# A change to a kernel

A Trainium2 kernel in raw Bass. Each change is traced through the code before it is run; then its result is given, and at the end why.

## The inputs

From the reference program:

~~~python
D_MODEL = 1024
BATCH = 1
SEQ = 512
DEPTH = 2
HEAD_DIM = 64
CONV_CH = D_MODEL // 4
CONV_WIDTH = 31
ATT_WIDTH = 3 * D_MODEL // 8
N_ATT_HEADS = ATT_WIDTH // HEAD_DIM
DILATION_PAIRS = ((128, 1), (512, 4), (2048, 16))
ATT_BLOCK = 128
ALIBI_MAX_EXP = 8.0
MASK_VALUE = -1e30
REC_WIDTH = 3 * D_MODEL // 8
REC_KEY_DIM = 64
REC_VAL_DIM = 64
N_REC_HEADS = REC_WIDTH // REC_VAL_DIM
REC_KEY_WIDTH = N_REC_HEADS * REC_KEY_DIM
REC_CHUNK = 64
F_TINY = 1e-30
MIX_WIDTH = CONV_CH + ATT_WIDTH + REC_WIDTH
IN_SPLITS = (CONV_CH, CONV_CH, ATT_WIDTH, ATT_WIDTH, ATT_WIDTH,
             REC_KEY_WIDTH, REC_KEY_WIDTH, REC_KEY_WIDTH, REC_WIDTH, REC_WIDTH)
IN_COLS = sum(IN_SPLITS)
D_FF = ((8 * D_MODEL // 3 + 127) // 128) * 128
FFN_CONV_WIDTH = 3
N_MOD = 6
EPS = 1e-6
BLOCK = 128
ROPE_THETA = 10000.0
A_HEADS = 8
IDX_HEADS = 4
IDX_DIM = 64
TOPK_MAX = 256
B_Q_HEADS = 8
B_KV_HEADS = 2
WINDOW = 128
C_HEADS = 8
A_WIDTH = A_HEADS * HEAD_DIM
def setup_inputs(seed=0):
    out = dict(first_inputs(seed))
    for name, value in second_inputs(seed + 1).items():
        if name != "x":
            out[name + "_2"] = value
    return out
def setup_inputs(seed=0):
    import zlib
    import numpy as np
    out = dict(_drawn_inputs(seed))
    spreads = {}
    factors = {'norm1_w': 3.764,
     'conv_a_b': 8.0,
     'ln_a_w': 7.316,
     'ln_a_b': 8.0,
     'lb_gamma': 4.841,
     'rec_norm_w': 6.353,
     'norm_g_2': 8.0,
     'b_ada_2': 7.24,
     'sinks_2': 8.0,
     'w_br_a_2': 3.764,
     'w_br_b_2': 3.755}
    for name, (base, spread) in spreads.items():
        noise = np.random.default_rng([zlib.crc32(name.encode()), seed]).standard_normal(out[name].shape)
        drawn = base * np.exp(spread * noise) if base else spread * noise
        out[name] = __import__('jax').numpy.asarray(drawn.astype(out[name].dtype))
    for name, factor in factors.items():
        out[name] = (out[name] * factor).astype(out[name].dtype)
    return out
~~~

## The kernel

This version passes the check below. Parts that the changes do not touch are left out, as marked.

~~~python
from contextlib import ExitStack
import numpy as np
import concourse.bass as bass
from concourse import mybir
F32 = mybir.dt.float32
F32R = mybir.dt.float32r
U8 = mybir.dt.uint8
ALU = mybir.AluOpType
ACT = mybir.ActivationFunctionType
S = 512
D = 1024
KD = 8
NT = 4
# ... lines 14 to 27 left out
C_ID, C_ONE, C_BLK, C_ROT, C_NTRI, C_NONE, C_CAUS, C_SWA, C_COS, C_SIN = (
    0, 128, 256, 384, 512, 640, 768, 896, 1152, 1664)
C_W = 2176
# ... lines 31 to 39 left out
class Tally:
# ... lines 41 to 45 left out
    def up(self, name, *events, by=1):
        if name not in self.sems:
            self.sems[name] = self.ctx.enter_context(self.nc.semaphore(name))
            self.n[name] = 0
        self.n[name] += by
        if not self.real:
            for event in events:
                self.table[event] = (self.sems[name], self.n[name])
        return self.sems[name], by
    def up16(self, name, *events):
        return self.up(name, *events, by=16)
    def at(self, *event):
        return self.table[event] if self.real else (None, 0)
    def last(self, name):
        return (self.sems[name], self.n[name]) if self.real and name in self.sems else (None, 0)
class Go:
    def __init__(self, e):
        self.e, self.seen = e, {}
    def wait_ge(self, sem, value):
        if sem is not None and value > self.seen.get(sem.name, 0):
            self.seen[sem.name] = value
            self.e.wait_ge(sem, value)
class Quiet:
# ... lines 69 to 72 left out
    affine_select = dma_start = then_inc = wait_ge = preload_act_table_set = tensor_reduce = nothing
class Memory:
    def __init__(self, nc, ctx):
        base = (nc.sbuf_base + 31) // 32 * 32
        top = nc.sbuf_usable_end // 32 * 32
        at = [base]
        def sb(name, shape, dt=F32):
            t = nc.alloc_sbuf_tensor_at(name, shape, dt, offset=at[0])
# ... lines 81 to 86 stand in the diff
        self.xT = sb("xT", [128, KD, S])
        self.hh = sb("hh", [128, KD, S], F32R)
        self.hl = sb("hl", [128, KD, S], F32R)
# ... lines 90 to 97 left out
        self.small = sb("small", [128, 64])
        self.adaacc = [sb(f"adaacc{i}", [128, 256]) for i in range(2)]
        self.nrm = sb("nrm", [128, 2, 512])
# ... lines 101 to 114 stand in the diff
        self.onec = self.small[:, 61:62]
        self.stage = [sb(f"stage{i}", [128, 2048]) for i in range(8)]
        self.mst = sb("mstage", [128, 896])
        at[0] = work
# ... lines 119 to 138 left out
        at[0] = work
# ... lines 140 to 142 left out
        self.uv = [sb(f"uv{i}", [128, 512]) for i in range(3)]
        at[0] = work
        self.cq = sb("cq", [128, 4, 512])
        self.merged = nc.alloc_sbuf_tensor_at("merged", [128, 8, 512], F32, offset=at[0])
        self.ck = sb("ck", [128, 4, 512])
        self.cv = sb("cv", [128, 4, 512])
# ... lines 149 to 155 stand in the diff
        self.sel = sb("sel", [128, 1152])
        again = at[0]
        self.iq = sb("iq", [128, 2, 512])
        self.ik = sb("ik", [128, 512])
        then = at[0]
        at[0] = again
        self.bk = sb("bk", [128, 2, 512])
        self.bv = sb("bv", [128, 4, 128])
        at[0] = max(then, at[0])
# ... lines 165 to 173 left out
COST = {
# ... lines 175 to 179 left out
    "rl": (("PE", 1.0, True), ("DVE", 2.1, True)), "ro": (("PE", 2.0, True), ("ACT", 0.6, True)),
    "rn": (("PE", 0.9, True), ("ACT", 1.3, True), ("DVE", 1.5, True)), "cv": (("DVE", 3.1, True),),
    "ln1": (("PE", 1.7, True), ("DVE", 1.5, True), ("ACT", 1.2, True)), "ln2": (("PE", 1.7, True), ("ACT", 1.3, True)),
    "ln3": (("DVE", 1.5, True), ("ACT", 1.3, True)), "ln4": (("DVE", 1.5, True),), "row": (("ACT", 0.7, True), ("DVE", 0.8, True)),
    "gb": (("DMA", 5.0, True),),
    "rope": (("ACT", 0.7, True), ("POOL", 1.3, False)), "rest": (("PE", 0.9, True), ("DVE", 1.4, True)), "v2": (("ACT", 0.4, True),),
# ... lines 186 to 193 stand in the diff
    "s1": (("PE", 0.1, 0.2), ("DVE", 0.3, 0.28)), "sx": (("DVE", 0.3, 0.0), ("ACT", 1.1, 0.21)), "sn": (("DVE", 0.7, 0.13),),
    "s2": (("PE", 0.1, 0.22), ("ACT", 0.5, 0.22)), "s3": (("PE", 0.1, 0.24), ("ACT", 0.35, 0.0)),
}
# ... lines 197 to 206 left out
class Order:
# ... lines 208 to 212 left out
    def put(self, *unit):
        self.units.append(unit)
        if unit[0] == "banks":
            self.main_free, self.side_free = [0.0] * len(unit[1]), [0.0] * len(unit[2])
    def sums(self, n=None):
# ... lines 218 to 259 left out
        for engine, us, counts in cost_of(unit):
# ... lines 261 to 269 left out
    def weave(self, mains, *sides):
        done, parts = {}, []
        self.clock = dict.fromkeys(self.clock, max(self.clock.values()))
        ready = [0.0] * len(sides)
        sides = [list(s) for s in sides]
        mains = list(mains)
        while mains or parts or any(sides):
# ... lines 277 to 286 left out
            first = min(open_, default=None)
# ... lines 288 to 294 left out
            if not parts:
# ... lines 296 to 298 left out
                for unit in units:
                    if key is False:
                        parts.append((unit, unit))
                    else:
                        parts += [(("part", x, n, unit + (j,)), None) for x in range(n)] + [(unit + (j,), unit)]
            unit, name = parts.pop(0)
            end = self.run(unit, self.clock["PE"])
            if parts and name is None and parts[0][1]:
                unit, name = parts.pop(0)
                end = self.run(unit, end)
# ... lines 309 to 316 stand in the diff
    return a.rearrange("p (b w t) -> p b w t", w=2, t=t)[:, :, x, :]
def across(n, d):
    return [(i, (i * 128) // (2 * n) * (2 * n) + (n if d == 0 else 0)) for i in range(NT) if (i * 128) // n % 2 == d]
# ... lines 320 to 324 left out
def place_of(M, cfg, c, i, h):
    x = 2 * ((NT * c + i) % 2) + h
    S, P = (M.S4, M.PT) if cfg == "1" else (M.S4b, M.PTb)
    return S[:, x, :], P[:, x, :]
def of_pair(c, i):
    x = 2 * ((NT * c + i) % 2)
# ... lines 331 to 336 stand in the diff
def rope_of(M, name, c):
    if name == "ik":
        return M.ik[0:64, :], slice(0, 64)
    return {"iq": M.iq, "aq": M.aq, "ak": M.ak, "bq": M.bq, "bk": M.bk}[name][:, c, :], slice(0, 128)
def tensor_program(e, X):
    M, up, at, go, plan = X.M, X.tally.up, X.tally.at, Go(e), X.plan
    ps = M.ps
# ... lines 344 to 346 left out
    def take(pool, key):
        ids = pools[pool]
        b = ids[turn[pool] % len(ids)]
        turn[pool] += 1
        claim(b, key)
        return ps[b]
    def claim(b, key):
        if b in owner:
            go.wait_ge(*at("out", owner[b]))
        owner[b] = key
        X.bank[key] = b
    def mm(o, a, b, start, stop):
        return e.matmul(o, a, b, start=start, stop=stop, skip_group_check=True)
# ... lines 360 to 368 left out
    def features(j, tag, *tiles, part=(0, 1)):
        x, parts_ = part
        banks = [begun(t[0], x) for t in tiles]
# ... lines 372 to 378 left out
    def tokens(j, tag, key, x, tb, n, part):
        b = begun(key, part[0])
        ts = slice(128 * tb, 128 * tb + 128)
# ... lines 382 to 425 left out
    def rec_diagonal(l, p):
        go.wait_ge(*at("q_in", l, p))
        go.wait_ge(*at("gates", l, p))
        banks_ = [rec_bank(2 + h, ("rd", l, p, h)) for h in range(2)]
# ... lines 430 to 435 left out
    def rec_level(l, p, lv, d):
        n = 1 << lv
        go.wait_ge(*at("rec_up", l, p, lv - 1, d))
        banks_ = [rec_bank(2 * d + h, ("rl", l, p, lv, h, d)) for h in range(2)]
        for x, (i, c0) in enumerate(across(n, d) if lv >= 7 else [(i, 0) for i in range(NT)]):
# ... lines 441 to 475 left out
    def scores(cfg, l, c, i):
# ... lines 477 to 480 left out
        banks_ = [take("side", ("s1", cfg, l, c, i, h)) for h in range(2)]
# ... lines 482 to 486 left out
    def turn_scores(cfg, l, c, i):
# ... lines 488 to 490 left out
        for h in range(2):
            if h == 0 or n > 2:
                b, o = take("side", ("s2", cfg, l, c, i, h)), 0
            S = place_of(M, cfg, c, i, h)[0]
# ... lines 495 to 515 left out
    def up_value(l, ch, j):
# ... lines 517 to 525 left out
    def cqk(l, nm, c, j, part):
        features(j, ("m3", l), ((nm, l, c), 0, 128 * (c % 2), 128), part=part)
    def v2(l, nm, x, tb, j, part):
        tokens(j, ("m3", l), (nm, l, x, tb), 0, tb, 256, part)
    def rope(l, nm, c, c0, n, j, part):
        features(j, ("m3", l), (("rope", l, nm, c), 0, c0, n), part=part)
    def rest(l, nm, c):
# ... lines 533 to 535 left out
        mm(b[r, :], M.rot[r, r], M.rawt[X.slot["rope", l, nm, c]][r, :], True, True).then_inc(*up("pe_rest", ("rest", l, nm, c)))
# ... lines 537 to 542 left out
    def bv(l, j, part):
        features(j, ("m3", l), (("bv", l), 0, 128, 128), part=part)
    def bv_turn(l):
# ... lines 546 to 550 left out
        m.then_inc(*up("pe_bvt", ("bvt", l)))
    def gate(l, nm, c, j, part):
        features(j, ("m3", l), (("gate", l, nm, c), 0, 128 * (c % 2), 128), part=part)
    def merge_gate(l, nm, o, j, part):
        features(j, ("m3", l), (("mg", l, nm, o), 0, 128 * (o % 2), 128), part=part)
    def branch(l, nm, o, j, part):
        y = {"a": M.aq, "b": M.bq, "c": M.cq}[nm]
        b = begun(("br", l, nm, o), part[0])
        v = M.piece(M.raw[plan[j]["slot"]], plan[j], 0)
        go.wait_ge(*at("raw", j))
        for kk in range(4 * part[0] // part[1], 4 * (part[0] + 1) // part[1]):
            go.wait_ge(*at("gated", l, nm, kk))
# ... lines 563 to 594 stand in the diff
        go.wait_ge(*at("q_i", l, h // 2))
        go.wait_ge(*at("k_i", l))
        mm(b[:, 0:n], M.iq[r, h // 2, 128 * i:128 * i + 128], M.ik[r, 0:n], True, True).then_inc(*up("pe_index", ("ts", l, i, h)))
    def banks(main, side):
        pools["main"], pools["side"] = list(main), list(side)
    tiles = {"z": z, "q": q, "iv": iv, "g": g, "qk": qk, "a": a, "cqk": cqk, "v2": v2, "rope": rope, "bv": bv, "gate": gate,
             "mg": merge_gate, "br": branch}
    parts = {"adasum": adasum, "sqq": square_quick, "sq": square, "rd": rec_diagonal, "rl": rec_level, "ro": rec_out, "rn": rec_norm,
# ... lines 603 to 605 left out
    for who in ("sv", "c0"):
        go.wait_ge(*at("loaded", who))
# ... lines 608 to 613 left out
def scalar_program(e, X):
    M, up, at, last, go, plan = X.M, X.tally.up, X.tally.at, X.tally.last, Go(e), X.plan
    ps = M.ps
    tmp_turn, tmp_free = [0], [None, None]
    raw_turn, raw_free = [0], [[], []]
    def act(o, a, f, **k):
        return e.activation(o, a, f, **k)
    def bank(*key):
        return ps[X.bank.get(key, 0)]
# ... lines 623 to 637 left out
            go.wait_ge(*at(*event))
        raw_free[n] = list(events)
        return M.rawt[n][:, :]
# ... lines 641 to 646 stand in the diff
        act(M.small[:, 0:16], cc, ACT.Sigmoid).then_inc(*up("act_start", ("cond_s",)))
        go.wait_ge(*at("small", "lb_in"))
        act(M.small[:, 22:28], M.small[:, 22:28], ACT.Exp)
        act(M.small[:, 28:34], M.small[:, 28:34], ACT.Exp).then_inc(*up("act_start", ("lb_exp",)))
    def split(j):
# ... lines 652 to 656 left out
        act(M.wh[s][:, 0:n], M.raw[p["slot"]][:, 0:n], ACT.Copy).then_inc(*up("act_wh", ("wh", j)))
    def square_quick(tag, k):
        go.wait_ge(*(at("xf", tag, k) if tag != ("m1", 0) else at("loaded", "x")))
# ... lines 660 to 667 left out
    def inv_rms(tag):
        go.wait_ge(*at("squared", tag, KD - 1))
        act(M.rr[:, :], ps[7][:, :], ACT.Ln, bias=M.epsc, scale=1.0 / D).then_inc(*up("act_rr", ("out", ("sq", tag))))
        go.wait_ge(*last("act_rr"))
        act(M.rr[:, :], M.rr[:, :], ACT.Exp, scale=-0.5).then_inc(*up("act_rr", ("rr", tag)))
# ... lines 673 to 757 left out
    def rec_norm(l, p):
# ... lines 759 to 761 left out
        act(t, bank("rn", l, p)[:, :], ACT.Ln, bias=M.epsc, scale=1.0 / 64).then_inc(*up("act_rec", ("out", ("rn", l, p))))
        go.wait_ge(*last("act_rec"))
        act(t, t, ACT.Exp, scale=-0.5).then_inc(*up("act_rec", ("rec_rms", l, p)))
# ... lines 765 to 768 left out
    def ln_var(l):
        go.wait_ge(*at("ln2", l))
        lnexp()
        act(M.apad[:, 1, 0:512], bank("ln2", l)[:, :], ACT.Ln, bias=M.epsc, scale=1.0 / 256).then_inc(*up("act_ln", ("out", ("ln2", l))))
        go.wait_ge(*last("act_ln"))
        act(M.apad[:, 1, 0:512], M.apad[:, 1, 0:512], ACT.Exp, scale=-0.5).then_inc(*up("act_ln", ("ln_rstd", l)))
    def ln_gate(l):
        for c in range(2):
            go.wait_ge(*at("normed", l, c))
            act(M.apad[:, c, 0:512], M.ca[:, c, :], ACT.Sigmoid, bias=M.vec("lnb", l * 2 + c)).then_inc(*up("act_ln", ("ln_sig", l, c)))
    def exponents(cfg, l, c, i):
        (mx, ng, sm, rc), _, _, _ = attention(M, cfg)
        n, two = 128 * len(keys_of(cfg, i)), of_pair(c, i)
        go.wait_ge(*at("top", cfg, l, c, i))
        for h in range(2):
            S, x = place_of(M, cfg, c, i, h)[0], two.start + h
            act(S[:, 0:n], S[:, 0:n], ACT.Exp, bias=ng[:, x:x + 1], accum_out=sm[:, x:x + 1]).then_inc(
                *up("act_exp", ("exp", cfg, l, c, i)))
        if cfg == "b":
            act(rc[:, two], rc[:, two], ACT.Exp).then_inc(*up("act_exp", ("exp_sink", l, c, i)))
    def turn_scores(cfg, l, c, i):
        n = len(keys_of(cfg, i))
# ... lines 791 to 797 stand in the diff
                act(place_of(M, cfg, c, i, h)[1][:, 0:128 * n], bank("s2", cfg, l, c, i, h)[:, 0:128 * n], ACT.Copy).then_inc(
                    *up("act_turned", ("out", ("s2", cfg, l, c, i, h)), ("turned", cfg, l, c, i)))
        else:
            go.wait_ge(*at("s2", cfg, l, c, i, 1))
            P = (M.PT if cfg == "1" else M.PTb)[:, of_pair(c, i), 0:128 * n]
            act(P, bank("s2", cfg, l, c, i, 0)[:, 0:256 * n].rearrange("p (h t) -> p h t", h=2), ACT.Copy).then_inc(
                *up("act_turned", ("out", ("s2", cfg, l, c, i, 0)), ("turned", cfg, l, c, i)))
    def values(cfg, l, c, i):
        q = attention(M, cfg)[1]
        go.wait_ge(*at("s3", cfg, l, c, i))
        act(q[:, c, 128 * i:128 * i + 128], bank("s3", cfg, l, c, i)[:, 0:128], ACT.Copy).then_inc(
# ... lines 809 to 811 left out
    def conv3_centre(key, dst, ch, l, *free):
# ... lines 813 to 815 left out
        act(dst, bank(*key)[:, :], ACT.Copy, scale=M.vec("cf", (l * 44 + ch) * 3 + 1)).then_inc(*up("act_conv", ("centre", key)))
    def up_gate(l, ch0, j):
        for ch in (ch0, ch0 + 1):
            s = ch % 4
            conv3_centre(("ug", l, ch), M.ug[s][:, :], ch, l, ("fl", l, ch - 4) if ch >= 4 else ("hl", ("m2", l), KD - 1))
            go.wait_ge(*at("conv3", ("ug", l, ch)))
            act(M.ug[s][:, :], M.ug[s][:, :], ACT.Gelu).then_inc(*up("act_gelu", ("gelu", l, ch)))
    def up_value(l, ch, j):
        conv3_centre(("uv", l, ch), M.uv[ch % 3][:, :], NFF + ch, l, ("gated_f", l, ch - 3) if ch >= 3 else ("hl", ("m2", l), KD - 1))
    def up_split(l, ch):
        gr, i = ch // 8, ch % 8
        go.wait_ge(*at("gated_f", l, ch))
        if gr == 2:
            go.wait_ge(*at("f_used", l, 0))
        act(M.fh[gr % 2][:, i, :], M.ug[ch % 4][:, :], ACT.Copy).then_inc(*up("act_fh", ("fh", l, ch)))
    def cqk(l, nm, c, j):
# ... lines 832 to 834 left out
    def v2(l, nm, x, tb, j):
# ... lines 836 to 839 left out
    def rope(l, nm, c, c0, n, j):
        r = rope_of(M, nm, c)[1]
        b = bank("rope", l, nm, c)
        go.wait_ge(*at("main", ("rope", l, nm, c)))
        raw_slot(("rope", l, nm, c), ("rope_cos", l, nm, c), ("rest", l, nm, c))
        if nm == "ik":
            act(M.ik[64:68, :], b[64:68, :], ACT.Copy).then_inc(*up("act_rope", ("iw_raw", l)))
        act(M.rawt[X.slot["rope", l, nm, c]][r, :], b[r, :], ACT.Copy).then_inc(*up("act_rope", ("out", ("rope", l, nm, c)), ("rope_raw", l, nm, c)))
    def ik_copy(l):
        go.wait_ge(*at("roped", l, "ik", 0))
        go.wait_ge(*at("iw", l))
        act(M.ik[64:128, :], M.ik[0:64, :], ACT.Copy).then_inc(*up("act_ik", ("k_i", l)))
    def bk_copy(l):
        go.wait_ge(*at("roped", l, "bk", 0))
        act(M.bk[64:128, 1, :], M.bk[64:128, 0, :], ACT.Copy).then_inc(*up("act_bk"))
        act(M.bk[0:64, 1, :], M.bk[64:128, 0, :], ACT.Copy).then_inc(*up("act_bk"))
        go.wait_ge(*last("act_bk"))
        act(M.bk[64:128, 0, :], M.bk[0:64, 0, :], ACT.Copy).then_inc(*up("act_bk", ("k_b", l, 0)))
    def bv(l, j):
        go.wait_ge(*at("main", ("bv", l)))
        raw = raw_slot(("bv", l), ("bvt", l))
        act(raw, bank("bv", l)[:, :], ACT.Copy).then_inc(*up("act_bv", ("out", ("bv", l)), ("bv_raw", l)))
    def bv_turn(l):
        go.wait_ge(*at("bvt", l))
        act(M.bv[:, :, :], bank("bvt", l)[:, :].rearrange("p (a c) -> p a c", a=4), ACT.Copy).then_inc(
            *up("act_bv", ("out", ("bvt", l)), ("v_b", l)))
    def gate(l, nm, c, j):
        go.wait_ge(*at("main", ("gate", l, nm, c)))
        raw = raw_slot(("gate", l, nm, c), ("gated", l, nm, c))
        act(raw, bank("gate", l, nm, c)[:, :], ACT.Tanh, scale=0.5).then_inc(*up("act_gate", ("gate_tanh", l, nm, c)))
    def merge_gate(l, nm, o, j):
# ... lines 871 to 900 stand in the diff
        before = (l, i, h - 2) if h > 1 else (l, i - 1, h + 2) if i > 1 else None
        go.wait_ge(*(at("weighed", *before) if before else at("hl", ("m3", l), KD - 1)))
        act(M.nrm[:, h % 2, 0:n], bank("ts", l, i, h)[:, 0:n], ACT.Relu).then_inc(
            *up("act_index", ("out", ("ts", l, i, h)), ("relu", l, i, h)))
    parts = {"start": start, "loaded": loaded, "split": split, "sqq": square_quick, "sq": square, "mod": modulate, "rms": inv_rms, "row": row,
# ... lines 906 to 912 stand in the diff
    e.dma_start(M.xT[:, :, :], X.T["xT"].rearrange("(k p) s -> p k s", p=128)).then_inc(*X.tally.up16("x_in", ("loaded", "x")))
    for who in ("sv", "c0"):
        go.wait_ge(*at("loaded", who))
# ... lines 916 to 929 left out
def vector_program(e, X):
    M, up, at, last, go, plan = X.M, X.tally.up, X.tally.at, X.tally.last, Go(e), X.plan
    ps = M.ps
    acc_turn = {}
    def bank(*key):
        return ps[X.bank.get(key, 0)]
    def tt(o, a, b, op):
        return e.tensor_tensor(o, a, b, op)
    def ts(o, a, s0, s1, op0, op1=None):
        return e.tensor_scalar(o, a, s0, s1, op0) if op1 is None else e.tensor_scalar(o, a, s0, s1, op0, op1)
    def stt(o, a, s, b, op0, op1):
        return e.scalar_tensor_tensor(out=o, in0=a, scalar=s, in1=b, op0=op0, op1=op1)
    def loaded():
        for who in ("c1", "x", "m"):
            go.wait_ge(*at("loaded", who))
# ... lines 945 to 993 left out
    def adasum(chunk_):
        which, l, j = chunk_
        dst, bias, per = (M.mod1, "bada", 48) if which == 1 else (M.mod2, "bada2", 24)
# ... lines 997 to 1008 left out
    def modulate(tag, before):
# ... lines 1010 to 1013 left out
        shift, scale = mod[:, c:c + 8], mod[:, c + 8:c + 16]
# ... lines 1015 to 1103 left out
    def rec_level(l, p, lv, d):
# ... lines 1105 to 1114 left out
        if lv < 7:
# ... lines 1116 to 1118 left out
            for h in range(2):
                b = bank("rl", l, p, lv, h, d)
                go.wait_ge(*(at("placed", l, p, lv - 1, h, 1) if lv else at("diagonal", l, p, h)))
                e.copy_predicated(half4(diagonal(M, h)), mk.broadcast_to([128, NT, 64 // n, n]),
                                  b[:, 0:256].rearrange("p (i b t) -> p i b t", i=NT, t=n)).then_inc(
                    *up("dve_placed", ("out", ("rl", l, p, lv, h, d)), ("placed", l, p, lv, h, d)))
    def rec_norm(l, p):
        b, t = bank("ro", l, p), M.tmp[X.slot.get(("ro", l, p), 0)]
        go.wait_ge(*at("rec_rms", l, p))
        if p < 2:
            stt(M.sg[:, p, :], b[:, :], M.vec("rnw", 3 * l + p), t, ALU.mult, ALU.mult).then_inc(
                *up("dve_rec_out", ("out", ("ro", l, p)), ("rec_normed", l, p)))
        else:
            tt(t, b[:, :], t, ALU.mult).then_inc(*up("dve_rec_out", ("out", ("ro", l, p))))
            go.wait_ge(*last("dve_rec_out"))
            go.wait_ge(*at("sg", l, p))
            stt(M.sg[:, p, :], t, M.vec("rnw", 3 * l + p), M.sg[:, p, :], ALU.mult, ALU.mult).then_inc(
                *up("dve_rec_out", ("rec_normed", l, p), ("mix", l, 5 + p)))
    def scores(cfg, l, c, i):
        (mx, ng, sm, rc), _, _, _ = attention(M, cfg)
        if tile_before(cfg, l, c, i):
            go.wait_ge(*at("s2", *tile_before(cfg, l, c, i), 1))
# ... lines 1141 to 1147 stand in the diff
        go.wait_ge(*at("s1", cfg, l, c, i))
        for h in range(2):
            if cfg == "1":
                bias = M.Gb[h][:, 384 - 128 * i:896 - 128 * i]
            elif cfg == "a":
                bias = M.caus if i == 0 else M.sel[:, SELAT[i]:SELAT[i] + n]
            else:
                bias = M.swab[:, 256 - n:256]
# ... lines 1156 to 1159 left out
    def exponents(cfg, l, c, i):
        (mx, ng, _, rc), _, _, _ = attention(M, cfg)
        two = of_pair(c, i)
        go.wait_ge(*at("biased", cfg, l, c, i))
        if cfg == "b":
            sinks = M.vec("sink", 8 * l + 2 * c, 2)
            tt(mx[:, two], mx[:, two], sinks, ALU.max).then_inc(*up("dve_scores"))
            go.wait_ge(*last("dve_scores"))
            tt(rc[:, two], sinks, mx[:, two], ALU.subtract)
        ts(ng[:, two], mx[:, two], -1.0, None, ALU.mult).then_inc(*up("dve_scores", ("top", cfg, l, c, i)))
    def normalize(cfg, l, c, i):
        (mx, ng, sm, rc), _, _, _ = attention(M, cfg)
        two = of_pair(c, i)
        go.wait_ge(*at("exp", cfg, l, c, i))
        if cfg == "b":
            go.wait_ge(*at("exp_sink", l, c, i))
            tt(sm[:, two], sm[:, two], rc[:, two], ALU.add).then_inc(*up("dve_probs"))
            go.wait_ge(*last("dve_probs"))
        e.reciprocal(rc[:, two], sm[:, two]).then_inc(*up("dve_probs"))
        go.wait_ge(*last("dve_probs"))
# ... lines 1180 to 1206 left out
        for ch in (ch0, ch0 + 1):
            conv3(("ug", l, ch), M.ug[ch % 4][:, :], ch, l)
    def up_value(l, ch, j):
# ... lines 1210 to 1220 left out
    def final(tag, w):
        go.wait_ge(*at("rr", tag))
        for k in range(KD):
            stt(M.xT[:, k, :], M.xT[:, k, :], M.vec(w, k), M.rr[:, :], ALU.mult, ALU.mult).then_inc(
                *up("dve_x", ("xf", ("m3", 0) if w == "fin" else "out", k)))
    def rest(l, nm, c):
# ... lines 1227 to 1229 left out
        if nm == "bk":
            go.wait_ge(*at("ts", l, 3, 3))
        tt(dst, b[r, :], M.sin[r, :], ALU.mult).then_inc(*up("dve_rope", ("out", ("rest", l, nm, c))))
        go.wait_ge(*last("dve_rope"))
# ... lines 1234 to 1236 left out
    def iw(l):
        go.wait_ge(*at("iw", l))
        ts(M.iw[:, :, :].rearrange("p a b -> p (a b)"), bank("iw", l)[:, 0:16], 0.0625, None, ALU.mult).then_inc(
            *up("dve_iw", ("out", ("iw", l)), ("iw_in", l)))
    def gate(l, nm, c, j):
# ... lines 1242 to 1244 left out
        stt(raw, raw, 1.0, bank("gate", l, nm, c)[:, :], ALU.add, ALU.mult).then_inc(*up("dve_gate", ("out", ("gate", l, nm, c))))
        go.wait_ge(*last("dve_gate"))
        go.wait_ge(*at("att", nm, l, c))
        tt(y[:, c, :], y[:, c, :], raw, ALU.mult).then_inc(*up("dve_gate", ("gated", l, nm, c)))
    def branch(l, nm, o, j):
        raw = M.rawt[X.slot.get(("mg", l, nm, o), 0)][:, :]
        go.wait_ge(*at("mg_tanh", l, nm, o))
        go.wait_ge(*at("main", ("br", l, nm, o)))
# ... lines 1253 to 1269 stand in the diff
        go.wait_ge(*at("relu", l, i, h))
        if h == 0:
            go.wait_ge(*at("iw_in", l))
            m = ts(sc, M.nrm[:, 0, 0:n], M.iw[:, i, 0:1], None, ALU.mult)
        else:
            go.wait_ge(*last("dve_index"))
            m = stt(sc, M.nrm[:, h % 2, 0:n], M.iw[:, i, h:h + 1], sc, ALU.mult, ALU.add)
        m.then_inc(*up("dve_index", ("weighed", l, i, h)))
    def top_rounds(l, i, r0, r1):
        sc = M.sel[:, SELAT[i]:SELAT[i] + 128 * (i + 1)]
        for r in range(r0, r1):
            if r == 0:
                go.wait_ge(*at("index_masked", l, i))
            else:
                go.wait_ge(*last("dve_index"))
            e.max(M.m8[:, :], sc).then_inc(*up("dve_index"))
            go.wait_ge(*last("dve_index"))
            e.match_replace(sc, M.m8[:, :], sc, -3e38).then_inc(*up("dve_index"))
        if r1 == 16:
            go.wait_ge(*last("dve_index"))
            ts(sc, sc, -2e38, -8 * BIG, ALU.is_gt, ALU.mult).then_inc(*up("dve_index", ("sel", l, i)))
    parts = {"start": start, "loaded": loaded, "split": split, "ada0": ada_first, "ada": ada, "adasum": adasum, "sq": square,
# ... lines 1292 to 1298 stand in the diff
        if kind in parts:
            parts[kind](*rest_)
def gpsimd_program(e, X):
    M, up, at, last, go = X.M, X.tally.up, X.tally.at, X.tally.last, Go(e)
    def loaded():
        for who in ("c1", "x"):
            go.wait_ge(*at("loaded", who))
    def bias(l, c):
        go.wait_ge(*(at("biased", "1", l, c - 1) if c else at("hl", ("m1", l), KD - 1)))
        for h in range(2):
            e.dma_start(M.Gb[h], X.T["gb"][2 * c + h, :, :]).then_inc(*X.tally.up16("bias_in", ("bias", l, c)))
    def up_value(l, ch, j):
        go.wait_ge(*at("gelu", l, ch))
        go.wait_ge(*at("conv3", ("uv", l, ch)))
        e.tensor_tensor(M.ug[ch % 4][:, :], M.ug[ch % 4][:, :], M.uv[ch % 3][:, :], ALU.mult).then_inc(*up("pool_gate", ("gated_f", l, ch)))
    t1_free = [None, None]
    def rope(l, nm, c, c0, n, j):
        r = rope_of(M, nm, c)[1]
        n = X.slot.get(("rope", l, nm, c), 0)
        go.wait_ge(*at("rope_raw", l, nm, c))
        if t1_free[n] is not None:
# ... lines 1320 to 1330 stand in the diff
        e.affine_select(out=M.sel[:, a0:a0 + 128], in_=M.sel[:, a0:a0 + 128], compare_op=ALU.is_ge, fill=-BIG, base=0,
                        pattern=[[-1, 128]], channel_multiplier=1).then_inc(*up("pool_index", ("index_masked", l, i)))
    def branch(l, nm, o, j):
        if nm != "c":
            go.wait_ge(*at("branched", l, nm, o))
# ... lines 1336 to 1342 stand in the diff
        if kind in parts:
            parts[kind](*rest_)
def sync_program(e, X):
    M, T, up16, at, go, plan = X.M, X.T, X.tally.up16, X.tally.at, Go(e), X.plan
    for n, p in enumerate(X.first):
        e.dma_start(M.stage[n][:, :].rearrange("p (k n) -> p k n", k=KD), p["src"]).then_inc(*up16(f"stage_in{n}", ("stage", n)))
    e.dma_start(M.cst[:, 256:C_W], T["cst"][:, 256:C_W]).then_inc(*up16("c1_in", ("loaded", "c1")))
    e.dma_start(M.mst[:, :], T["msk"]).then_inc(*up16("m_in", ("loaded", "m")))
# ... lines 1351 to 1390 left out
def head_steps(cfg, l, n, first, bias=False):
    scores, rest, tiles = [], [], [(c, i) for c in range(n) for i in range(NT)]
# ... lines 1393 to 1395 left out
        after = first(c) + ([("gb", l, c)] if bias else [])
# ... lines 1397 to 1402 left out
def order_block1(o, l):
# ... lines 1404 to 1408 left out
        before = [("rl", l, p - 1, 8, d) for d in range(2)] if p else None
# ... lines 1410 to 1433 left out
    scores, att = head_steps("1", l, 3, lambda c: [("qk", l, c, 1), ("iv", l, 2, 3)], True)
# ... lines 1435 to 1462 left out
    def up(c0, n):
        for ch in range(c0, c0 + n, 2):
            o.put("ug", l, ch, o.use(("upg", l, ch)))
            settle()
            j = o.use(("upv", l, ch))
            for x in range(2):
                o.put("uv", l, ch + x, j)
                settle()
                late.append(ch + x)
# ... lines 1472 to 1489 left out
    down(1, 8)
    down(2, 6, ("m1", 1) if l == 0 else ("fin", 0))
# ... lines 1492 to 1498 stand in the diff
    def turned(tiles, before=None):
        for key, nm, c, c0 in tiles:
            main([("rope", l, nm, c, c0, 128)], 4, key)
# ... lines 1502 to 1513 left out
    before = turned([(("iq", l) if c == 0 else None, "iq", c, 128 * c) for c in range(2)])
    main([("rope", l, "ik", 0, 0, 68)], 4, ("ik", l))
    main_rest(before)
    tiles = [((nm, l, c // 2) if c % 2 == 0 else None, nm, c, 128 * (c % 2)) for nm in ("aq", "ak") for c in range(4)]
# ... lines 1518 to 1521 left out
    before = turned(tiles[1:], ("aq", 0))
# ... lines 1523 to 1527 left out
    before = turned([(("bq", l, c // 2) if c % 2 == 0 else None, "bq", c, 128 * (c % 2)) for c in range(4)])
    def gates(nm, after):
        for x in range(2):
            for c in (2 * x, 2 * x + 1):
                main([("gate", l, nm, c)], 4, (nm + "g", l, x) if c % 2 == 0 else None, after if c == 0 else None)
                if nm == "c" and c == 0:
                    main_rest(before)
        for x in range(4):
            for c in range(2):
# ... lines 1537 to 1543 stand in the diff
    for unit in (("rest", l, "bk", 0), ("bkc", l), ("bvt", l)):
# ... lines 1545 to 1562 stand in the diff
    order_out(o, 2, l)
def order_rows3(o, l):
    for k in range(KD):
        o.put("row", ("o3", l), k)
def make_order(o, first):
# ... lines 1568 to 1593 left out
        self.M = Memory(nc, ctx)
        self.plan = prepared(make_plan(T))
        self.first = first_chunks(T)
        self.order = make_order(Order(self.plan), self.first)
        self.bank, self.slot = {}, {}
# ... lines 1599 to 1602 left out
def build(nc, T, out):
    with ExitStack() as ctx:
        X = Work(nc, ctx, T, out)
# ... lines 1606 to 1667 left out
        def up(c0, n):
            for ch in range(c0, c0 + n, 2):
                add(("upg", l, ch), (T["w_up"], l, 0, KD, 128 * ch, 256))
                add(("upv", l, ch), (T["w_up"], l, 0, KD, FF + 128 * ch, 256))
# ... lines 1672 to 1705 left out
    at = len(plan)
# ... lines 1707 to 1709 left out
    at = len(plan)
    ffn(1)
    strew(ada(1, 1, (5,)) + ada(2, 0, (1, 0, 2)), at)
    at = len(plan)
# ... lines 1714 to 1742 left out
        same = (i[:, None] >> (v + 1)) == (i[None, :] >> (v + 1))
# ... lines 1744 to 1754 left out
def kernel(**inputs):
# ... lines 1756 to 1765 left out
    parts = [columns(x["c"]), columns(x["c_2"]), columns(x["b_ada"]), columns(x["b_ada_2"]), columns(x["norm1_w"]),
# ... lines 1767 to 1780 left out
~~~

## The check

Each version is built for the chip and then run in the instruction-level simulator with its race detector on. The run must end, and the outputs must be finite and agree with the reference within bounds. A version can fail by a data race, a semaphore race, a deadlock, NaN or inf, wrong values, a read of memory that it has not written, or a refusal by the build. The simulator fills memory that was never written with NaN and refuses most reads of bytes that still belong to an earlier tile.

## Change 1, to the kernel above

~~~diff
--- before.py
+++ after.py
@@ -81,6 +81,9 @@
             at[0] += (int(np.prod(shape[1:])) * (1 if dt == U8 else 4) + 31) // 32 * 32
             assert at[0] <= top, (name, at[0] - top)
             return t
+        def rounded(name, shape, offset):
+            return nc.alloc_sbuf_tensor_at(name, shape, F32R, offset=offset)
+        self.cst_r = rounded("cst_r", [128, C_W], at[0])
         self.cst = cst = sb("cst", [128, C_W])
         self.sv = sb("sv", [128, SV_W])
         self.msk = sb("msk", [128, 7 * 128], U8)
@@ -101,14 +104,12 @@
         self.rr = sb("rr", [128, 512])
         work = at[0]
         self.ps = [ctx.enter_context(nc.psum_tensor(f"ps{i}", [128, 512], F32)) for i in range(8)]
-        self.ident = cst[:, C_ID:C_ID + 128]
+        self.ident = self.cst_r[:, C_ID:C_ID + 128].bitcast(F32)
         self.ones = cst[:, C_ONE:C_ONE + 128]
         self.blk = cst[:, C_BLK:C_BLK + 128]
         self.rot = cst[:, C_ROT:C_ROT + 128]
-        self.ntri = cst[:, C_NTRI:C_NTRI + 128]
-        self.none = cst[:, C_NONE:C_NONE + 128]
         self.caus = cst[:, C_CAUS:C_CAUS + 128]
-        self.swab = cst[:, C_SWA:C_SWA + 256]
+        self.swab = self.cst_r[:, C_SWA:C_SWA + 256].bitcast(F32)
         self.cos = cst[:, C_COS:C_COS + 512]
         self.sin = cst[:, C_SIN:C_SIN + 512]
         self.epsc = self.small[:, 60:61]
@@ -149,7 +150,9 @@
         self.aq = sb("aq", [128, 4, 512])
         self.ak = sb("ak", [128, 4, 512])
         self.av = sb("av", [128, 4, 512])
+        self.S4b_r = rounded("s4_r", [128, 4, 512], at[0])
         self.S4b = sb("s4", [128, 4, 512])
+        self.PTb_r = rounded("pt_r", [128, 4, 512], at[0])
         self.PTb = sb("pt", [128, 4, 512])
         self.rawt = [sb(f"rawt{i}", [128, 512]) for i in range(2)]
         self.t1s = [sb(f"t1s{i}", [128, 512]) for i in range(2)]
@@ -186,8 +189,9 @@
     "cqk": (("ACT", 1.3, True),), "gate": (("ACT", 0.6, True), ("DVE", 1.4, True)), "mg": (("ACT", 0.6, True),), "br": (("DVE", 0.7, True),),
     "bv": (("ACT", 0.6, True),), "bvt": (("PE", 0.5, True), ("ACT", 0.6, True)), "iw": (("PE", 0.5, True), ("DVE", 0.2, True)),
     "ikc": (("ACT", 0.6, True),), "bkc": (("ACT", 2.0, True),),
-    "c1": (("PE", 2.2, True), ("ACT", 6.2, True), ("DVE", 0.9, True)), "c2": (("PE", 4.6, True), ("ACT", 2.2, True)),
-    "c3": (("PE", 2.2, True), ("DVE", 0.7, True)), "ts": (("PE", 0.7, True), ("ACT", 0.5, True), ("DVE", 0.7, True)),
+    "c1": (("PE", 1.4, True), ("ACT", 3.3, True), ("DVE", 1.3, True)), "ch": (("ACT", 1.1, True), ("POOL", 2.2, True)),
+    "c2": (("PE", 1.7, True), ("ACT", 1.1, True)), "c3": (("PE", 0.7, True), ("ACT", 0.4, True)),
+    "ts": (("PE", 0.7, True), ("ACT", 0.5, True), ("DVE", 0.7, True)),
     "tm": (("POOL", 0.5, True),), "tr": (("DVE", 1.3, True),),
 }
 COST_BY_KEYS = {
@@ -309,8 +313,7 @@
             if name:
                 done[name] = end
 SELAT = {1: 0, 2: 256, 3: 640}
-OFF = (0, 0, 0, 384)
-BK_ = (0, 1, 2, 1)
+C_BANKS = ((2, 4), (5, 6))
 def rows_of(h):
     return slice(64 * (h % 2), 64 * (h % 2) + 64)
 def half(a, t, x):
@@ -331,6 +334,20 @@
     return slice(x, x + 2)
 def keys_of(cfg, i):
     return range(NT) if cfg == "1" else range(i + 1) if cfg == "a" else range(max(i - 1, 0), i + 1)
+C_COLS = (384, 384, 512)
+def sticks(M, c, u, h):
+    n, x = C_COLS[u], 2 * ((3 * c + u) % 2) + h
+    return M.S4b[:, x, 0:n], M.PTb[:, x, 0:n]
+def blocks_of(u):
+    if u == 0:
+        return (0, 0, 0, True), (128, 0, 1, False), (256, 1, 1, True)
+    return [(128 * j, j, u + 1, j == u + 1) for j in range(u + 2)]
+def sticks_rounded(M, c, u, h):
+    n, x = C_COLS[u], 2 * ((3 * c + u) % 2) + h
+    return M.S4b_r[:, x, 0:n], M.PTb_r[:, x, 0:n]
+def step_before(c, u):
+    n = 3 * c + u - 2
+    return (n // 3, n % 3) if n >= 0 else None
 def tile_before(cfg, l, c, i):
     n = NT * c + i - 2
     return (cfg, l, n // NT, n % NT) if n >= 0 else ("a", l, 3, n + NT) if cfg == "b" else None
@@ -563,32 +580,43 @@
             m = mm(b[:, :], v[:, kk, 128 * (o % 2):128 * (o % 2) + 128], y[:, kk, :], kk == 0, kk == 3)
         if part[0] + 1 == part[1]:
             m.then_inc(*up("pe_tile", ("main", ("br", l, nm, o)), ("w_used", j)))
-    def zbank(i, a0=0, n=None):
-        b = ps[(4, 5, 6)[BK_[i]]]
-        return b[:, OFF[i] + a0:OFF[i] + (512 - 128 * i if n is None else n)]
-    def c_scores(l, h):
-        r, c = rows_of(h), h // 2
+    def c_scores(l, c, u):
         go.wait_ge(*at("q_c", l, c))
         go.wait_ge(*at("k_c", l, c))
-        for x, i in enumerate((0, 3, 2)):
-            claim(4 + x, ("cx", l, h, i))
-        for i in range(NT):
-            m = mm(zbank(i), M.ck[r, c, 128 * i:128 * i + 128], M.cq[r, c, 128 * i:512], i < 3, True)
-        m.then_inc(*up("pe_c", ("c1", l, h)))
-    def c_after(l, h):
-        go.wait_ge(*at("c_soft", l, h))
-        for i in range(NT):
-            for x in range(i, NT):
-                mm(zbank(i, 128 * (x - i)), M.ntri if i == x else M.none, M.S4b[:, x, 0:512 - 128 * x], False, True)
-            m = mm(zbank(i, 0, 128), M.ident, M.swab[:, 0:128], False, True)
-        m.then_inc(*up("pe_c", ("c2", l, h)))
-    def c_values(l, h):
-        b = take("side", ("c3", l, h))
-        go.wait_ge(*at("c_probs", l, h))
+        for b in range(2):
+            claim(C_BANKS[(3 * c + u) % 2][b], ("c1", l, c, u, b))
+        banks_ = [ps[n] for n in C_BANKS[(3 * c + u) % 2]]
+        for o, j, i, diagonal_ in blocks_of(u):
+            for h in range(2):
+                r = rows_of(h)
+                mm(banks_[h][:, o:o + 128], M.ck[r, c, 128 * j:128 * j + 128], M.cq[r, c, 128 * i:128 * i + 128], o == 0, False)
+        for o, j, i, diagonal_ in blocks_of(u):
+            for h in range(2) if diagonal_ else ():
+                m = mm(banks_[h][:, o:o + 128], M.cst_r[:, C_ID:C_ID + 128], M.cst_r[:, C_SWA:C_SWA + 128], False, False)
+        m.then_inc(*up("pe_c", ("c1", l, c, u)))
+    def c_after(l, c, u):
+        go.wait_ge(*at("c_low", l, c, u))
+        ntri, none = M.cst_r[:, C_NTRI:C_NTRI + 128], M.cst_r[:, C_NONE:C_NONE + 128]
+        for h in range(2):
+            z = ps[C_BANKS[(3 * c + u) % 2][h]]
+            for s in reversed(sticks_rounded(M, c, u, h)):
+                m = mm(z[:, 0:C_COLS[u]], ntri, s, False, False)
+                if u == 0:
+                    m = mm(z[:, 128:256], none, s[:, 256:384], False, False)
+                for x in range(1, u + 2 if u else 0):
+                    m = mm(z[:, 0:128 * x].rearrange("p (j t) -> p j t", t=128), none,
+                           s[:, 128 * x:128 * x + 128].rearrange("p (j t) -> p j t", j=1).broadcast_to([128, x, 128]), False, False)
+        m.then_inc(*up("pe_c", ("c2", l, c, u)))
+    def c_values(l, c, u):
+        b = take("side", ("c3", l, c, u))
+        go.wait_ge(*at("c_probs", l, c, u))
         go.wait_ge(*at("v_c", l))
-        for i in range(NT):
-            m = mm(b[rows_of(h), 128 * i:512], M.cv[:, i, 64 * h:64 * h + 64], M.PTb[:, i, 0:512 - 128 * i], i == 0, i == NT - 1)
-        m.then_inc(*up("pe_c", ("c3", l, h)))
+        for o, j, i, diagonal_ in blocks_of(u):
+            for h in range(2):
+                t0 = 128 * i if u == 0 else 0
+                m = mm(b[rows_of(h), t0:t0 + 128], M.cv[:, j, 128 * c + 64 * h:128 * c + 64 * h + 64],
+                       sticks(M, c, u, h)[1][:, o:o + 128], j == 0, diagonal_)
+        m.then_inc(*up("pe_c", ("c3", l, c, u)))
     def index_scores(l, i, h):
         b = take("side", ("ts", l, i, h))
         r, n = rows_of(h), 128 * (i + 1)
@@ -641,6 +669,8 @@
     def loaded():
         for who in ("c1", "x"):
             go.wait_ge(*at("loaded", who))
+        for o, n in ((C_ID, 128), (C_NTRI, 256), (C_SWA, 256)):
+            act(M.cst_r[:, o:o + n], M.cst[:, o:o + n], ACT.Copy).then_inc(*up("act_consts", ("rounded",)))
     def start():
         cc = M.vec("c", 0, 16)
         go.wait_ge(*at("small", "consts"))
@@ -791,7 +821,7 @@
         if tile_before(cfg, l, c, i):
             go.wait_ge(*at("s3", *tile_before(cfg, l, c, i)))
         if (cfg, c) == ("a", 0):
-            go.wait_ge(*at("c3", l, 7))
+            go.wait_ge(*at("c3", l, 3, 2))
         if n > 2:
             for h in range(2):
                 go.wait_ge(*at("s2", cfg, l, c, i, h))
@@ -871,30 +901,37 @@
         go.wait_ge(*at("main", ("mg", l, nm, o)))
         raw = raw_slot(("mg", l, nm, o), ("merged", l, nm, o))
         act(raw, bank("mg", l, nm, o)[:, :], ACT.Tanh, scale=0.5).then_inc(*up("act_gate", ("out", ("mg", l, nm, o)), ("mg_tanh", l, nm, o)))
-    def zbank(i):
-        return ps[(4, 5, 6)[BK_[i]]][:, OFF[i]:OFF[i] + 512 - 128 * i]
-    def c_scores(l, h):
-        go.wait_ge(*at("c1", l, h))
-        if h:
-            go.wait_ge(*at("c2", l, h - 1))
-        else:
+    def c_scores(l, c, u):
+        go.wait_ge(*at("c1", l, c, u))
+        if step_before(c, u):
+            go.wait_ge(*at("c2", l, *step_before(c, u)))
+        if (c, u) == (0, 0):
             lnexp()
-        for i in range(NT):
-            sp = M.S4b[:, i, 0:512 - 128 * i]
-            if i == 3:
-                go.wait_ge(*at("c_plus", l, h, 1))
-            act(sp, zbank(i), ACT.Abs).then_inc(*up("act_c"))
-            go.wait_ge(*last("act_c"))
-            act(sp, sp, ACT.Exp, scale=-1.0).then_inc(*up("act_c"))
-            go.wait_ge(*last("act_c"))
-            act(sp, sp, ACT.Ln, bias=M.onec).then_inc(*up("act_c", ("c_ln", l, h, i)))
-    def c_after(l, h):
-        go.wait_ge(*at("c2", l, h))
-        if h:
-            go.wait_ge(*at("c3", l, h - 1))
-        for i in range(NT):
-            act(M.PTb[:, i, 0:512 - 128 * i], zbank(i), ACT.Exp).then_inc(
-                *up("act_c", ("out", ("cx", l, h, i)), ("c_probs", l, h)))
+        parts_ = [sticks(M, c, u, b)[0] for b in range(2)]
+        for b in range(2):
+            act(parts_[b], ps[C_BANKS[(3 * c + u) % 2][b]][:, 0:C_COLS[u]], ACT.Abs).then_inc(*up("act_c", ("c_abs", l, c, u, b)))
+        for b in range(2):
+            go.wait_ge(*at("c_abs", l, c, u, b))
+            act(parts_[b], parts_[b], ACT.Exp, scale=-1.0).then_inc(*up("act_c", ("c_exp", l, c, u, b)))
+        for b in range(2):
+            go.wait_ge(*at("c_exp", l, c, u, b))
+            act(parts_[b], parts_[b], ACT.Ln, bias=M.onec).then_inc(*up("act_c", ("c_ln", l, c, u, b)))
+    def c_high(l, c, u):
+        if step_before(c, u):
+            go.wait_ge(*at("c3", l, *step_before(c, u)))
+        for b in range(2):
+            go.wait_ge(*at("c_plus", l, c, u, b))
+            act(sticks_rounded(M, c, u, b)[1], sticks(M, c, u, b)[0], ACT.Copy).then_inc(*up("act_c", ("c_high", l, c, u, b)))
+    def c_after(l, c, u):
+        go.wait_ge(*at("c2", l, c, u))
+        for b in range(2):
+            act(sticks(M, c, u, b)[1], ps[C_BANKS[(3 * c + u) % 2][b]][:, 0:C_COLS[u]], ACT.Exp).then_inc(
+                *up("act_c", ("out", ("c1", l, c, u, b)), ("c_probs", l, c, u)))
+    def c_values(l, c, u):
+        n, t0 = (256, 0) if u == 0 else (128, 128 * (u + 1))
+        go.wait_ge(*at("c3", l, c, u))
+        act(M.cq[:, c, t0:t0 + n], bank("c3", l, c, u)[:, 0:n], ACT.Copy).then_inc(
+            *up("act_values", ("out", ("c3", l, c, u)), ("att", "c", l, c)))
     def index_scores(l, i, h):
         n = 128 * (i + 1)
         go.wait_ge(*at("ts", l, i, h))
@@ -906,7 +943,7 @@
              "z": z, "q": q, "iv": iv, "g": g, "qk": qk, "a": a, "rd": rec_diagonal, "rl": rec_level, "ro": rec_out,
              "rn": rec_norm, "ln1": ln_mean, "ln2": ln_var, "ln3": ln_gate, "sx": exponents, "s2": turn_scores, "s3": values,
              "lnexp": out_begins, "ug": up_gate, "uv": up_value, "fs": up_split, "cqk": cqk, "v2": v2, "rope": rope, "ikc": ik_copy,
-             "bkc": bk_copy, "bv": bv, "bvt": bv_turn, "gate": gate, "mg": merge_gate, "c1": c_scores, "c2": c_after,
+             "bkc": bk_copy, "bv": bv, "bvt": bv_turn, "gate": gate, "mg": merge_gate, "c1": c_scores, "ch": c_high, "c2": c_after, "c3": c_values,
              "ts": index_scores}
     e.dma_start(M.sv[:, :], X.T["sv"]).then_inc(*X.tally.up16("sv_in", ("loaded", "sv")))
     e.dma_start(M.cst[:, 0:256], X.T["cst"][:, 0:256]).then_inc(*X.tally.up16("c0_in", ("loaded", "c0")))
@@ -1141,7 +1178,7 @@
         if cfg == "1":
             go.wait_ge(*at("bias", l, c))
         if (cfg, c) == ("a", 0):
-            go.wait_ge(*at("c2", l, 7))
+            go.wait_ge(*at("c2", l, 3, 2))
         n = 128 * len(keys_of(cfg, i))
         if cfg == "a" and i:
             go.wait_ge(*at("sel", l, i))
@@ -1253,17 +1290,12 @@
         dst = M.merged[:, o, :] if nm == "c" else raw
         stt(dst, raw, 1.0, bank("br", l, nm, o)[:, :], ALU.add, ALU.mult).then_inc(
             *up("dve_branch", ("out", ("br", l, nm, o)), ("merged" if nm == "c" else "branched", l, nm, o)))
-    def zbank(i):
-        return ps[(4, 5, 6)[BK_[i]]][:, OFF[i]:OFF[i] + 512 - 128 * i]
-    def c_scores(l, h):
-        for i in range(NT):
-            sp = M.S4b[:, i, 0:512 - 128 * i]
-            go.wait_ge(*at("c_ln", l, h, i))
-            stt(sp, zbank(i), 0.0, sp, ALU.max, ALU.add).then_inc(*up("dve_c", ("c_plus", l, h, i)))
-    def c_values(l, h):
-        r = rows_of(h)
-        go.wait_ge(*at("c3", l, h))
-        e.tensor_copy(M.cq[r, h // 2, :], bank("c3", l, h)[r, :]).then_inc(*up("dve_c", ("out", ("c3", l, h)), ("att", "c", l, h // 2)))
+    def c_scores(l, c, u):
+        for b in range(2):
+            sp = sticks(M, c, u, b)[0]
+            go.wait_ge(*at("c_ln", l, c, u, b))
+            stt(sp, ps[C_BANKS[(3 * c + u) % 2][b]][:, 0:C_COLS[u]], 0.0, sp, ALU.max, ALU.add).then_inc(
+                *up("dve_c", ("c_plus", l, c, u, b)))
     def index_scores(l, i, h):
         n = 128 * (i + 1)
         sc = M.sel[:, SELAT[i]:SELAT[i] + n]
@@ -1292,7 +1324,7 @@
              "mod": modulate, "row": row, "q": q, "g": g, "a": a, "cv": conv, "ln1": ln_mean, "ln3": ln_scale, "ln4": ln_out,
              "rd": rec_diagonal, "rl": rec_level, "rn": rec_norm, "s1": scores, "sx": exponents, "sn": normalize, "out": out, "ug": up_gate,
              "uv": up_value, "fs": up_split, "down": down, "final": final, "rest": rest, "iw": iw, "gate": gate, "br": branch,
-             "c1": c_scores, "c3": c_values, "ts": index_scores, "tr": top_rounds}
+             "c1": c_scores, "ts": index_scores, "tr": top_rounds}
     for who in ("sv", "c0"):
         go.wait_ge(*at("loaded", who))
     for kind, *rest_ in X.order:
@@ -1320,11 +1352,11 @@
             go.wait_ge(*at(*t1_free[n]))
         t1_free[n] = ("roped", l, nm, c)
         e.tensor_tensor(M.t1s[n][r, :], M.rawt[n][r, :], M.cos[r, :], ALU.mult).then_inc(*up("pool_rope", ("rope_cos", l, nm, c)))
-    def c_scores(l, h):
-        for i in range(NT):
-            go.wait_ge(*at("c_plus", l, h, i))
-            e.affine_select(out=M.S4b[:, i, 0:128], in_=M.S4b[:, i, 0:128], compare_op=ALU.is_gt, fill=0.0, base=0,
-                            pattern=[[1, 128]], channel_multiplier=-1).then_inc(*up("pool_c", ("c_soft", l, h)))
+    def c_low(l, c, u):
+        for b in range(2):
+            low, high = sticks_rounded(M, c, u, b)
+            go.wait_ge(*at("c_high", l, c, u, b))
+            e.tensor_tensor(low, sticks(M, c, u, b)[0], high.bitcast(F32), ALU.subtract).then_inc(*up("pool_c", ("c_low", l, c, u)))
     def index_mask(l, i):
         a0 = SELAT[i] + 128 * i
         go.wait_ge(*at("weighed", l, i, 3))
@@ -1336,7 +1368,7 @@
             go.wait_ge(*at("merged", l, "c" if nm == "a" else "a", o))
             raw = M.rawt[X.slot.get(("mg", l, nm, o), 0)]
             e.tensor_tensor(M.merged[:, o, :], M.merged[:, o, :], raw[:, :], ALU.add).then_inc(*up("pool_merge", ("merged", l, nm, o)))
-    parts = {"loaded": loaded, "gb": bias, "uv": up_value, "rope": rope, "c1": c_scores, "tm": index_mask, "br": branch}
+    parts = {"loaded": loaded, "gb": bias, "uv": up_value, "rope": rope, "ch": c_low, "tm": index_mask, "br": branch}
     for who in ("sv", "c0"):
         go.wait_ge(*at("loaded", who))
     for kind, *rest_ in X.order:
@@ -1492,7 +1524,7 @@
 def order_block2(o, l):
     o.sums()
     o.put("mod", ("m3", l), ("o3", 0) if l else ("m2", 1))
-    o.put("banks", (0, 1, 2), (3, 7))
+    o.put("banks", (0, 1), (3, 7))
     mains = []
     def main(units, parts, key=None, after=None):
         mains.append((units, parts, key, after))
@@ -1537,7 +1569,7 @@
                 main([("mg", l, nm, 2 * x + c)], 4, (nm + "m", l, x) if c == 0 else None)
             for c in range(2):
                 main([("br", l, nm, 2 * x + c)], 2, (nm + "br", l, x) if c == 0 else None)
-    main([("banks", (0, 1, 2), (3, 7, 4, 5, 6))], 1, False, [("c3", l, 7)])
+    main([("banks", (0, 1, 2), (3, 7, 4, 5, 6))], 1, False, [("c3", l, 3, 2)])
     gates("c", None)
     main([("rope", l, "bk", 0, 0, 128)], 4, ("bkv", l), [("tr", l, 3, 15, 16)])
     main([("bv", l)], 4)
@@ -1545,18 +1577,20 @@
         main([unit], 1, False)
     gates("a", [("s3", "a", l, 3, 3)])
     gates("b", [("s3", "b", l, 3, 3)])
-    side_c = []
-    for h in range(8):
-        side_c.append((("c1", l, h), [("cqk", l, "ck", h // 2)] + ([("c2", l, h - 1)] if h else [])))
-        side_c.append((("c2", l, h), [("c1", l, h), ("v2", l, "cv", 1, 3)]))
-        side_c.append((("c3", l, h), [("c2", l, h)]))
+    side_c, side_d = [], []
+    steps = [(c, u) for c in range(4) for u in range(3)]
+    for n, (c, u) in enumerate(steps):
+        side_c.append((("c1", l, c, u), [("cqk", l, "ck", c)] + ([("c2", l) + steps[n - 2]] if n > 1 else [])))
+        side_c.append((("ch", l, c, u), [("c1", l, c, u)] + ([("c3", l) + steps[n - 2]] if n > 1 else [])))
+        side_d.append((("c2", l, c, u), [("ch", l, c, u)]))
+        side_d.append((("c3", l, c, u), [("c2", l, c, u), ("v2", l, "cv", 1, 3)]))
     index = []
     for i in range(1, NT):
         index += [(("ts", l, i, h), [("ikc", l)]) for h in range(4)] + [(("tm", l, i), None)]
         index += [(("tr", l, i, r, r + 1), None) for r in range(16)]
-    sides = [side_c, index]
+    sides = [side_c, side_d, index]
     for cfg in "ab":
-        first = [("tr", l, 3, 15, 16), ("c3", l, 7), ("v2", l, "av", 1, 3)] if cfg == "a" else [("bkc", l), ("bvt", l), ("s3", "a", l, 3, 3)]
+        first = [("tr", l, 3, 15, 16), ("c3", l, 3, 2), ("v2", l, "av", 1, 3)] if cfg == "a" else [("bkc", l), ("bvt", l), ("s3", "a", l, 3, 3)]
         sides += head_steps(cfg, l, 4, lambda c, first=first: first)
     o.weave(mains, *sides)
     order_rows3(o, l)
~~~

### Trace

1. Hunks in order.
- `Memory`: `cst_r` aliases `cst`, `s4_r` aliases `s4`, `pt_r` aliases `pt`, all F32R. `ident` and `swab` become F32 bitcasts of `cst_r`, and `ntri`/`none` go.
- Costs: "ch" is added, and c1/c2/c3 are re-priced.
- Helpers: `C_BANKS`, `C_COLS`, `sticks`, `blocks_of`, `step_before`.
- PE: `c_scores`, `c_after` and `c_values` now go per (c, u), the first two on banks 2,4 / 5,6.
- ACT: constant rounding, `c_scores`, new `c_high`, `c_after`, and new `c_values` writing `cq`. The cfg "a" wait moves to ("c3", l, 3, 2).
- DVE: `c_scores` is reshaped, `c_values` removed, and the "a" wait moves to ("c2", l, 3, 2).
- Pool: `affine_select` is replaced by the subtraction `c_low`.
- Order: main banks are (0,1), and sides become `side_c`, `side_d` and `index`.

2. Do the aliases share bytes? `rounded("cst_r", ..., at[0])` precedes `cst = sb(...)`, which uses the same `at[0]`. The same holds for `s4_r` and `pt_r`. `at[0]` does not advance for an alias, so no space is added.

3. Who writes F32R bytes before an F32R matmul? ACT `loaded` copies C_ID 0..128, C_NTRI 512..768 (which covers C_NONE at 640) and C_SWA 896..1152 into `cst_r`. It waits for c1, and c0 is waited on in the preamble. The high part is written by an ACT Copy into `sticks_rounded[1]`, and the low part by a Pool `tensor_tensor` into `sticks_rounded[0]`. Each F32R matmul has both operands F32R, and every one has such a writer.

4. Nothing waits on ("rounded",) by name. Does PE read the constants too early? `c_scores` waits for `q_c`, an event in block 2, from ACT work queued long after `loaded`. The Trainium skill's PSUM page states that ScalarE's queue is strict FIFO. The unchanged `exponents` also publishes its un-incremented `tt(rc...)` through the following `ts`. The first readers of `ident` in block 1 lie partly in lines left out. No printed line shows one ahead of the rewrite, so a residual risk remains there.

5. Block geometry. u=0 has offsets 0,128,256 for (key,query) (0,0),(0,1),(1,1), 384 columns. u=1 has keys 0,1,2 with query 2, 384 columns. u=2 has keys 0..3 with query 3, 512 columns. That makes ten blocks, the whole lower triangle, and each bank holds at most 2048 bytes.

6. Does the start flag lose data in `c_scores`? Only `o == 0` starts, once per head bank. Later blocks find clear bits and overwrite. The mask matmul then adds to the diagonal block, whose bits are set. `stop` stays False throughout. The PSUM page gives `last_mm` no effect, and `mm` carries `skip_group_check=True`.

7. Does removing `affine_select` let future keys in? `swab[:, 0:128]` is now added before softplus instead of at the end. Its previous-block half permits column > partition, the same strict relation as the removed `[[1,128]]`, -1, `is_gt`. A masked z is about `-8 * BIG`. Abs then Exp(-x) gives 0, Ln(0+1) gives 0, and max(z,0)+0 gives 0. The softplus is zero as before, and the final Exp gives 0 without inf.

8. `c_after`: `ntri` is applied to every block. For u=0 the only later key of (0,1) is (1,1), hence `z[:,128:256]` with `s[:,256:384]`. For u=2, x=1,2,3 subtract block x from columns 0..128x. This equals the old sums over x>i. The broadcast operand is [128,x,128] against an output viewed as [128,x,128]. Both parts are added, so high + low restores the softplus nearly to fp32, and the products are with constants of the triangular matrices.

9. `c_values`: does a second start harm u=0? Block (0,0) starts columns 0..128 and is complete. Block (0,1) starts 128..256 and clears the bits but not the data of the first. Block (1,1) accumulates onto set bits in 128..256. The heads write partitions 0..63 and 64..127, which are different quadrants. For u=1,2 only j=0 starts. The `cv` column 128c+64h equals the old 64 times global head.

10. Slots and banks. n=0 uses sticks 0,1 and banks 2,4; n=1 uses 2,3 and 5,6; n=2 returns to 0,1 and 2,4. PE n=2 `claim` waits for ("out", ("c1", l, 0, 0, b)), incremented by ACT `c_after`. ACT overwrites S4b after `c2` of n-2. `c_high` overwrites PTb after `c3` of n-2. At n=11, `step_before` gives n=9, (3,0), with the same parity.

11. In-place work inside a step. ACT Exp waits for `c_abs` and Ln for `c_exp`. DVE waits for `c_ln`, `c_high` for `c_plus`, and Pool for `c_high`. PE waits for `c_low`, whose table entry is the second increment. ACT `c_after` overwrites the high part after `c2`, which follows `c_low`, so Pool has read it.

12. Can two engines meet in one PSUM bank? ACT Abs of both banks precedes the Ln that DVE awaits. PE `c2` waits through c_low, c_high and c_plus. ACT reads again after `c2`. The chain closes each pair. Bank 2 is handed over through `owner` in `claim`, and the main pool regains it only after ("c3", l, 3, 2).

13. Does writing the output into `cq` destroy queries? u=0 writes 0..256, u=1 256..384, u=2 384..512. Each follows `c3` of its own step, after which those queries are no longer needed. The DVE gate waits for ("att","c",l,c), whose last entry is u=2. `merged` starts after `cq` and covers ck and cv, and is written only after gated c work.

14. Deadlock? `side_c` n needs c2 or c3 of n-2. `side_d` needs `ch` n, then c2 and v2. Each runtime wait points to an earlier unit or an earlier engine in the same unit. For n=2, c2 of n=0 depends only on ch 0, so no cycle forms. "ch" is in COST and in the ACT and Pool tables, and "c3" has moved to the ACT table.

15. The cfg "a" guards cover reuse: DVE waits for the last `c2` before S4b, ACT for the last `c3` before PTb. The riskiest new access is the in-place rewrite of `ident`, ordered for block 2 by ACT queue order and `q_c`; its early readers are unprinted. The expected result is a clean run.

Verdict before the run: it passes the check (chance of passing: 77 in 100).

### Result

The version passed the check. It also gave the right result on a Trainium2 chip.

## Why change 1 passed

A near version failed with a data race:

~~~text
PsumBankConflict: PSUM bank conflict (core 0): PE WRITE(ps2) and the earlier PE WRITE(ps2) both use PSUM bank 2, partitions 0-31, and nothing orders them: the earlier instruction is PE instruction #6821 and engine PE is only synchronized with PE instructions through #6808. PSUM collision: two Tensor Engine matmuls from different row tiles (stationary operands at SBUF partitions 0 and 64, tiling mode 64x128) write the same PSUM bank quadrant (partitions 0-127 and 0-127) without ordering. The PE array runs different row tiles of one tiling mode concurrently; on trn2 this is NRT error 1004 (PSUM_COLLISION) at 4 or more fp32 columns per matmul and silently wrong sums at 1-2 columns.
[cut]
~~~

From that version to this one (the hunks that bear on the fault; 4 others are left out):

~~~diff
--- before.py
+++ after.py
@@ -335,10 +335,14 @@
 def keys_of(cfg, i):
     return range(NT) if cfg == "1" else range(i + 1) if cfg == "a" else range(max(i - 1, 0), i + 1)
-C_COLS = ((256, 512), (384, 384), (512, 512))
-def sticks(M, c, u, b):
-    n, x = C_COLS[u][b], 2 * ((3 * c + u) % 2) + b
+C_COLS = (384, 384, 512)
+def sticks(M, c, u, h):
+    n, x = C_COLS[u], 2 * ((3 * c + u) % 2) + h
     return M.S4b[:, x, 0:n], M.PTb[:, x, 0:n]
-def sticks_rounded(M, c, u, b):
-    n, x = C_COLS[u][b], 2 * ((3 * c + u) % 2) + b
+def blocks_of(u):
+    if u == 0:
+        return (0, 0, 0, True), (128, 0, 1, False), (256, 1, 1, True)
+    return [(128 * j, j, u + 1, j == u + 1) for j in range(u + 2)]
+def sticks_rounded(M, c, u, h):
+    n, x = C_COLS[u], 2 * ((3 * c + u) % 2) + h
     return M.S4b_r[:, x, 0:n], M.PTb_r[:, x, 0:n]
 def step_before(c, u):
@@ -583,34 +587,21 @@
             claim(C_BANKS[(3 * c + u) % 2][b], ("c1", l, c, u, b))
         banks_ = [ps[n] for n in C_BANKS[(3 * c + u) % 2]]
-        def score(b, o, h, j, i):
-            r = rows_of(h)
-            mm(banks_[b][:, o:o + 128], M.ck[r, c, 128 * j:128 * j + 128], M.cq[r, c, 128 * i:128 * i + 128], True, False)
-        def mask(b, o):
-            return mm(banks_[b][:, o:o + 128], M.cst_r[:, C_ID:C_ID + 128], M.cst_r[:, C_SWA:C_SWA + 128], False, False)
-        if u == 0:
+        for o, j, i, diagonal_ in blocks_of(u):
             for h in range(2):
-                score(0, 128 * h, h, 0, 0)
-                for j in range(2):
-                    score(1, 256 * h + 128 * j, h, j, 1)
-                mask(0, 128 * h)
-                m = mask(1, 256 * h + 128)
-        else:
-            for j in range(u + 2):
-                for h in range(2):
-                    score(h, 128 * j, h, j, u + 1)
-            for h in range(2):
-                m = mask(h, 128 * (u + 1))
+                r = rows_of(h)
+                mm(banks_[h][:, o:o + 128], M.ck[r, c, 128 * j:128 * j + 128], M.cq[r, c, 128 * i:128 * i + 128], o == 0, False)
+        for o, j, i, diagonal_ in blocks_of(u):
+            for h in range(2) if diagonal_ else ():
+                m = mm(banks_[h][:, o:o + 128], M.cst_r[:, C_ID:C_ID + 128], M.cst_r[:, C_SWA:C_SWA + 128], False, False)
         m.then_inc(*up("pe_c", ("c1", l, c, u)))
     def c_after(l, c, u):
         go.wait_ge(*at("c_low", l, c, u))
         ntri, none = M.cst_r[:, C_NTRI:C_NTRI + 128], M.cst_r[:, C_NONE:C_NONE + 128]
-        for b in range(2):
-            z = ps[C_BANKS[(3 * c + u) % 2][b]]
-            n = C_COLS[u][b]
-            for s in reversed(sticks_rounded(M, c, u, b)):
-                m = mm(z[:, 0:n], ntri, s, False, False)
-                if u == 0 and b == 1:
-                    m = mm(z[:, :].rearrange("p (h j t) -> p h j t", h=2, j=2)[:, :, 0, :], none,
-                           s.rearrange("p (h j t) -> p h j t", h=2, j=2)[:, :, 1, :], False, False)
+        for h in range(2):
+            z = ps[C_BANKS[(3 * c + u) % 2][h]]
+            for s in reversed(sticks_rounded(M, c, u, h)):
+                m = mm(z[:, 0:C_COLS[u]], ntri, s, False, False)
+                if u == 0:
+                    m = mm(z[:, 128:256], none, s[:, 256:384], False, False)
                 for x in range(1, u + 2 if u else 0):
                     m = mm(z[:, 0:128 * x].rearrange("p (j t) -> p j t", t=128), none,
~~~

The place most easily broken is the pair of heads in `c_scores`. Each head contracts over 64 partitions, `r = rows_of(h)`, so head 0 uses the row tile at SBUF partition 0 and head 1 the one at 64. Both outputs cover partitions 0-127, and no wait stands between the matmuls.

The line that keeps this right is `mm(banks_[h][:, o:o + 128], M.ck[r, c, ...` : head 0 goes only to bank 2 or 5 and head 1 only to bank 4 or 6. `C_COLS = (384, 384, 512)` gives each head its own strip, also at u=0.

The near version had `score(0, 128 * h, h, 0, 0)` at u=0, which put both heads into one bank at columns 0 and 128. Even steps use banks 2 and 4, so the message's ps2 pair, with stationary operands at partitions 0 and 64, is likely these two score matmuls. Its u=1 and u=2 already used `score(h, ...)`.

The deciding rule is in the message and in the Trainium skill's PSUM page: different row tiles of one tiling mode may not write one bank quadrant unordered, although matmuls otherwise complete in program order. In `c_values` both heads share a bank, but each contracts over all 128 partitions of `M.cv`, so no split row tiles arise there.

The trace in hindsight. The forecast rested mainly on steps 6, 10, 11 and 12, which close the accumulation flags, slot reuse, in-place chain and cross-engine bank use. The main risk was not closed: step 12 asks only "Can two engines meet in one PSUM bank?", and no step asks whether two PE row tiles can. Step 6's "once per head bank" states the protecting layout without tying it to row tiles. Step 4 leaves the early readers of the rewritten `ident` to lines left out; the simulator pass settles that for the race detector, and the correct chip result adds one sound run. Step 7 infers the content of `swab` from its earlier use, which the correct values support.

To carry over. When per-head matmuls with 64-partition operands are repacked into PSUM banks, list the row tile, bank and quadrants of each write and check that heads at SBUF partitions 0 and 64 never write one bank quadrant without ordering, even at disjoint columns.
